# A change to a kernel

A Trainium2 kernel in raw Bass. Each change is traced through the code before it is run; then its result is given, and at the end why.

## The inputs

From the reference program:

~~~python
D_MODEL = 1024
BATCH = 1
SEQ = 512
DEPTH = 1
D_MIX = D_MODEL
D_A = D_MIX // 2
D_B = D_MIX - D_A
HEAD_A = 64
G_A = D_A // HEAD_A
HEAD_B = 64
H_B = D_B // HEAD_B
CHUNK = 128
DECAY_RANK = 64
ICLR_RANK = 64
LN_EPS = 1e-5
GN_EPS = 64e-5
ALPHA = (2 * DEPTH) ** 0.25
BETA = (8 * DEPTH) ** -0.25
N_COLS_A = 3 * D_A
N_COLS_B = 4 * D_B + DECAY_RANK + ICLR_RANK
N_COLS = N_COLS_A + N_COLS_B
DEPTH_2 = 2
N_MIXERS = 2
N_MLA = (DEPTH_2 + 1) // 2
N_HGRN = DEPTH_2 // 2
MLA_HEADS = 8
MLA_Q_LORA = 512
MLA_KV_LORA = 256
MLA_NOPE = 128
MLA_ROPE = 64
MLA_V = 128
ROPE_BASE = 10000.0
ATTN_BLOCK = 128
HGRN_HEADS = 8
HGRN_DK = D_MODEL // HGRN_HEADS
HGRN_DV = D_MODEL // HGRN_HEADS
HGRN_CHUNK = 32
D_FF = 4 * D_MODEL
EPS = 1e-6
_drawn_inputs = setup_inputs
def setup_inputs(seed=0):
    out = dict(first_inputs(seed))
    for name, value in second_inputs(seed + 1).items():
        if name != "x":
            out[name + "_2"] = value
    return out
def setup_inputs(seed=0):
    import zlib
    import numpy as np
    out = dict(_drawn_inputs(seed))
    spreads = {}
    factors = {'ln_v_g': 7.281,
     'ln_v_b': 28.845,
     'gn_g': 4.516,
     'gn_b': 3.895,
     'hgrn_lb_logits_2': 8.0,
     'b_spatial': 3.641}
    for name, (base, spread) in spreads.items():
        noise = np.random.default_rng([zlib.crc32(name.encode()), seed]).standard_normal(out[name].shape)
        drawn = base * np.exp(spread * noise) if base else spread * noise
        out[name] = __import__('jax').numpy.asarray(drawn.astype(out[name].dtype))
    for name, factor in factors.items():
        out[name] = (out[name] * factor).astype(out[name].dtype)
    return out
~~~

## The kernel

This version passes the check below. Parts that the changes do not touch are left out, as marked.

~~~python
from contextlib import ExitStack
import numpy as np
import concourse.bass as bass
from concourse import mybir
F32 = mybir.dt.float32
F32R = mybir.dt.float32r
I32 = mybir.dt.int32
ALU = mybir.AluOpType
ACT = mybir.ActivationFunctionType
AX = mybir.AxisListType.X
P = 128
def block_kernel(nc, x, c, w_ada, b_ada, w_in, mu_b, ln_v_g, ln_v_b, w_spatial, b_spatial, w0, w_up, a0, a_up,
# ... lines 13 to 15 left out
    T, D = x.shape[1], x.shape[2]
    KT = D // P
    TT = T // P
# ... lines 19 to 37 left out
    with ctx:
# ... lines 39 to 49 left out
        XH = at("resid", 24, [P, KT, T])
        AH = at("act_high", 40, [P, KT, T], F32R)
        AL = at("act_low", 56, [P, KT, T], F32R)
        M = at("mix_out", 72, [P, KT, T])
# ... lines 54 to 60 left out
        IDENT = at("ident", 138.5, [P, P])
# ... lines 62 to 64 left out
        SMALL = at("small", 140.375, [P, 96])
        CST = at("consts", 140.75, [P, 8])
# ... lines 67 to 74 left out
        U = at("u_act", 141, [P, JA, T])
# ... lines 76 to 85 left out
        CS = at("decay_sum", 149, [P, JA, T])
# ... lines 87 to 104 left out
        S = at("state", 113.25, [P, JA, CH])
# ... lines 106 to 180 left out
        OTOK = at("out_tok", 88, [P, TT, D])
        DIAG = at("rstd_diag", 134, [P, TT, P])
        DEVC = at("dev_cols", 140.5, [P, TT])
        RSTDC = at("rstd_cols", 140.53125, [P, TT])
        PREC = at("pre_cols", 140.5625, [P, TT])
        PRES = at("pre_scales", 140.59375, [P, TT])
        PB = [ctx.enter_context(nc.psum_tensor(f"bank{n}", [P, 512], F32)) for n in range(8)]
        rows, col_of = [], {}
        for name, src, n in (("gains", norm_gains.rearrange("l a (k p) -> (l a k) p", p=P), 8 * KT),
                             ("b_ada", b_ada.rearrange("(k p) -> k p", p=P), 3 * KT),
                             ("mu", mu_b.rearrange("(k p) -> k p", p=P), 17),
                             ("lb", hgrn_lb.rearrange("l (k p) -> (l k) p", p=P), 2 * HEADS),
                             ("ln_g", ln_g.rearrange("(k p) -> k p", p=P), KT),
                             ("ln_b", ln_b.rearrange("(k p) -> k p", p=P), KT),
# ... lines 195 to 211 left out
        def col(name, j=0, n=1, p0=0, p1=P):
            return COL[p0:p1, col_of[name] + j:col_of[name] + j + n]
        def gain(layer, which, k, n=1):
# ... lines 215 to 228 left out
        HALF = [slice(0, T // 2), slice(T // 2, T)]
        HALF_T = TT // 2
        SPLIT = 3
        WHOLE = KT - SPLIT
        OUTB = [PB[6], PB[7], PB[0], PB[1]]
# ... lines 234 to 293 left out
        mx_out, resid_ready = sem("mx_out"), sem("resid_ready")
        m_relu, m_hid, m_hidlo = sem("m_relu"), sem("m_hid"), sem("m_hidlo")
        nm_dev, pre_sq, gained = sem("nm_dev"), sem("pre_sq"), sem("gained")
# ... lines 297 to 301 left out
        g_dec, g_qdec, g_rstd, g_scaled, g_back = (sem("g_" + n) for n in ("dec", "qdec", "rstd", "scaled", "back"))
        half_done = sem("half_done")
        hf_sum, hf_stat, hf_dev, hf_diag, hf_rep = (sem("hf_" + n) for n in ("sum", "stat", "dev", "diag", "rep"))
        out_h = sem("out_h")
        out_t, out_r, stored = sem("out_t"), sem("out_r"), sem("stored")
# ... lines 307 to 323 left out
        def add_tile_squares(engine, use, src=M):
# ... lines 325 to 360 left out
        def _(sp):
            sp.dma_start(CSIL[:, 0:KT], c.rearrange("a (p j) -> (a p) j", j=KT)).then_inc(c_loaded, 16)
            for n in range(4):
                sp.dma_start(ADA[n % 4][:, :, :], ada_v[:, :, n * T:(n + 1) * T]).then_inc(ada_loaded[n % 4], 16)
            sp.dma_start(XTOK[:, :, :], x[0].rearrange("(t p) d -> p t d", p=P)).then_inc(x_loaded, 16)
            for j in range(2):
                sp.dma_start(WR[:, j, :, :], w_in_v[:, :, j * P:(j + 1) * P]).then_inc(w_loaded[j], 16)
            def load(c0, src, r=0, kt=8, m=P):
                if c0 >= 2:
                    sp.wait_ge(w_lo, c0 - 1 + r)
                sp.dma_start(WR[:, c0 % 2, 0:kt, 0:m], src).then_inc(w_loaded[c0 % 2], 16)
            for n in range(2, B0):
                load(A0 + n, w_in_v[:, :, n * P:(n + 1) * P])
                if n == 3:
                    sp.wait_ge(act_lo, 1)
                    sp.dma_start(ADA[0][:, :, :], ada_v[:, :, 4 * T:5 * T]).then_inc(ada_loaded[0], 16)
                elif n in (5, 6):
                    sp.wait_ge(ada_part, 5)
                    ks = slice((n - 5) * 4, (n - 4) * 4)
                    sp.dma_start(ADA[0][:, ks, :], ada_v[:, ks, 5 * T:6 * T]).then_inc(ada_loaded[0], 16)
            for n, m in enumerate(MIXES):
                load(B0 + n, w_in_v[:, :, (B0 + m) * P:(B0 + m + 1) * P])
            with sp.Fori(0, KT // 2) as i:
# ... lines 384 to 388 left out
            for g in range(VGRP):
                sp.wait_ge(w_lo, H0 + g - 1)
                for k in range(KVL):
                    sp.dma_start(WR[:, (H0 + g) % 2, k * 4:k * 4 + 4, :],
                                 ukv_v[:, k, :].rearrange("p (h a d) -> p h a d", a=2, d=P)[:, g * 4:g * 4 + 4, 1, :])\
                        .then_inc(w_loaded[(H0 + g) % 2], 16)
            def load_rope(n):
                sp.wait_ge(w_lo, rope_job(n) - 1)
                for h in range(2):
                    at0 = (n + h) * (NOPE + ROPE) + NOPE
                    sp.dma_start(WR[:, rope_job(n) % 2, 0:QL, h * ROPE:(h + 1) * ROPE],
# ... lines 400 to 406 left out
            with sp.Fori(0, KT // 2) as i:
                for s in range(2):
                    load(V0 + s, mla_o_v[:, :, bass.ds(i * 2 * P + s * P, P)], i * 2)
            def load_mlp(l, j0):
                with sp.Fori(0, NQ) as q:
                    with sp.Fori(0, KT // 2) as i:
                        for s in range(2):
                            load(j0 + s, w1_v[l][:, :, bass.ds(q * D + i * 2 * P + s * P, P)], q * 2 * KT + i * 2)
                    with sp.Fori(0, KT // 2) as i:
# ... lines 416 to 419 left out
            with sp.Fori(1, HEADS + 1) as h1:
                for j, part in enumerate((1, 0, 2, 3)):
                    load(G0 + j, hg_in_v[:, :, bass.ds(h1 * P + (part * D - P), P)], h1 * 4 - 4)
            with sp.Fori(0, KT // 2) as i:
                for s in range(2):
# ... lines 425 to 435 stand in the diff
            gp.memset(ONES[:, :], 1.0)
            gp.memset(IDENT[:, :], 0.0)
            gp.memset(BONES[:, :], 0.0)
            gp.memset(CST[:, 0:1], 1e-5)
            gp.memset(CST[:, 1:2], 1e-12)
            gp.memset(CST[:, 2:3], 64e-5)
            gp.memset(CST[:, 3:4], 1e-6)
            gp.memset(CST[:, 4:5], float(np.pi / 2))
            gp.memset(RSET[:, :], 1.0)
            gp.drain()
            gp.affine_select(out=IDENT[:, :], in_=IDENT[:, :], compare_op=ALU.not_equal, fill=1.0, base=0,
# ... lines 447 to 459 left out
            for name, src, n in rows:
                if name:
                    t, r = divmod(at_row, P)
                    gp.dma_start(ROWS[r:r + n, t, :], src).then_inc(par_loaded, 16)
# ... lines 464 to 469 left out
            def low_of_gained(norm, use):
                gp.wait_ge(act_lo, KT * USE[use] + 1)
                for k in range(1, KT):
                    gp.wait_ge(gained, KT * norm + k + 1)
# ... lines 474 to 481 left out
            def low_half(b, h):
                for k in range(KT):
                    n = (2 * b + h) * KT + k + 1
                    gp.wait_ge(gained, n + KT)
                    gp.wait_ge(act_hi, (USE[b] + h) * KT + k + 1)
                    gp.tensor_tensor(AL[:, k, HALF[h]], M[:, k, HALF[h]], AH[:, k, HALF[h]].bitcast(F32),
# ... lines 488 to 623 left out
        def _(pe):
# ... lines 625 to 640 left out
            def hold(*waits):
                waits = [(signal, pe.to_reg(n)) for signal, n in waits]
                pe.wait_ge(const_ready, 1)
                for signal, n in waits:
                    pe.wait_ge(signal, n)
# ... lines 646 to 899 left out
            def token_spread(b, h):
                pe.wait_ge(hf_diag, 2 * b + h + 1)
                pe.matmul(PB[3][:, HALF[h]], ONES[:, :],
                          DIAG[:, h * HALF_T:(h + 1) * HALF_T, :].rearrange("p t s -> p (t s)"),
                          start=True, stop=True).then_inc(hf_rep, 1)
            def tail(b, c0, fr, f0, n_act, hi, lo, ending=False):
# ... lines 906 to 910 left out
                for k in range(WHOLE, KT):
                    if k > WHOLE:
                        pe.wait_ge(fr, f0 + 3 + k - 1)
                    half_job(c0 + k, c0, tail_bank(c0, k, 1), 1, hi, lo, all_passes, last=lo,
                             hooks={2: lambda: token_stat(b, 0, n_act)} if k == WHOLE else None)                        .then_inc(job_done, 1)
# ... lines 916 to 965 left out
            pe.matmul(PB[3][:, :], ONES[:, :], M[:, KT - 1, :], start=False, stop=True).then_inc(ln_pe, 1)
# ... lines 967 to 969 left out
            def norm_sum(src=SQA, bank=2):
                norms[0] += 1
                pe.wait_ge(nm_dve, norms[0])
                pe.matmul(PB[bank][:, :], ONES[:, :], src[:, :], start=True, stop=True).then_inc(nm_pe, 1)
# ... lines 974 to 1003 left out
            def step(n, o):
# ... lines 1005 to 1013 left out
                def turn(q):
                    pe.wait_ge(h_pn, o * TT + q + 1)
                    for b in range(q + 1):
                        mm = pe.transpose(PB[4 + q % 2][:, b * P:(b + 1) * P], PRB[q][:, b * P:(b + 1) * P],
                                          IDENT[:, :])
                    mm.then_inc(h_pt, 1)
# ... lines 1020 to 1138 left out
            def hgrn(n, o, second=False):
# ... lines 1140 to 1192 left out
                def turn_outputs():
                    pe.wait_ge(g_scaled, o + 1)
                    for t in range(TT):
                        mm = pe.transpose(PB[5][:, t * P:(t + 1) * P], OTK[:, t, :], IDENT[:, :])
# ... lines 1197 to 1212 left out
            def turn_values(n, o):
                pe.wait_ge(free["g"], n * 4 + 5)
                for t in range(TT):
                    mm = pe.transpose(PB[7][:, t * P:(t + 1) * P], VF[:, t * P:(t + 1) * P], IDENT[:, :])
# ... lines 1217 to 1223 left out
            def third_job(k0, k1):
                wh, wl = SPARE[W0 + 2]
                pe.wait_ge(w_lo, W0 + 3)
                for k in range(k0, k1):
# ... lines 1228 to 1233 left out
            part(W0, (free["go"], 1), "hgrn_o", KT - 1, KT, HH, HL)
            part(W0 + 1, (free["go"], 2), "hgrn_o", KT - 1, KT, HH, HL)
            third_job(KT - 1, KT)
            whole_jobs(W0, free["go"], 0, HH, HL, first=3)
            tail(2, W0, free["go"], 0, squares_at(2), HH, HL)
# ... lines 1239 to 1262 stand in the diff
            act.activation(CSIL[:, KT:2 * KT], CSIL[:, 0:KT], ACT.Silu).then_inc(c_ready, 1)
            def high(c0, r=0, kt=8, m=P):
                act.wait_ge(w_loaded[c0 % 2], loads(c0) * 16 + r * 8)
                if c0 >= 2:
                    act.wait_ge(job_done, c0 - 1 + r)
                act.activation(WH[:, c0 % 2, 0:kt, 0:m], WR[:, c0 % 2, 0:kt, 0:m], ACT.Copy).then_inc(w_hi, 1)
            def x_evicted(k):
                act.wait_ge(x_turned, k + 1)
                act.activation(XH[:, k, :], PB[X_BANK[k]][:, :], ACT.Copy).then_inc(x_read, 1)
# ... lines 1272 to 1280 left out
            for k in range(KT):
                act.drain()
                act.activation(AH[:, k, :], XH[:, k, :], ACT.Identity, scale=MOD[:, KT + k:KT + k + 1],
# ... lines 1284 to 1305 left out
            act.activation(SMALL[:, 64:96], SMALL[:, 32:64], ACT.Sqrt, scale=1.0 / HB, bias=CST[:, 0:1])\
                .then_inc(v_sd, 1)
            flat = "p h s -> p (h s)"
            def prepare(k):
                t0 = bass.ds(k * CH, CH)
                act.activation(EL[:, :, :], CS[:, :, t0], ACT.Exp, scale=-KAPPA)
                act.activation(ENL[:, :, :], CS[:, :, t0], ACT.Exp, scale=KAPPA)
                act.activation(EX[:, :, :], SIG[:, :, t0], ACT.Exp, scale=-KAPPA)
                act.drain()
                act.sem_inc(ch_exp, 1)
            def shifted(n):
# ... lines 1317 to 1319 left out
                act.activation(PR[:, n % 2, 1:T + 1], PB[(B0 + n) % 2][:, :], ACT.Copy).then_inc(p_copied, 1)
                act.drain()
                act.sem_inc(free["b"], 1)
            for n in range(4 * JA + 1):
# ... lines 1324 to 1332 left out
                elif n == 8:
# ... lines 1334 to 1338 left out
                    act.activation(HST[:, :], PB[2][0:NH, :], ACT.Sqrt, bias=CST[0:NH, 1:2]).then_inc(hs_sd, 1)
# ... lines 1340 to 1343 left out
            def values(k):
                for half in range(2):
                    act.activation(VS[:, :, half * CH:(half + 1) * CH],
                                   RKVG[:, 2 * JA:3 * JA, bass.ds(k * CH, CH)], ACT.Copy)
                act.drain()
                act.sem_inc(ch_vs, 1)
            def step(k1, s1, k2, s2, k3, s3):
                if k1 is not None:
# ... lines 1352 to 1354 left out
                    for a in range(2):
                        rows_ = slice((1 - a) * CH, (2 - a) * CH)
                        act.activation(UV[s1][rows_, a::2, :],
                                       PB[6][rows_, :].rearrange("p (h d) -> p h d", d=HB)[:, a::2, :], ACT.Copy)
                    act.activation(BKT[s1][:, :, :].rearrange(flat), PB[5][:, :], ACT.Copy)
# ... lines 1360 to 1362 left out
                    act.activation(X1T[:, :, :].rearrange(flat), PB[2][:, 0:JA * CH], ACT.Copy).then_inc(pw_act, 1)
                    values(following(k1))
                if k2 is not None:
                    act.wait_ge(in_pe, k2 * 4 + 2)
                    act.activation(FMT[:, :, :].rearrange(flat), PB[5][:, 0:JA * CH], ACT.Copy)
                    act.activation(TDT[:, :, :].rearrange(flat), PB[6][:, 0:JA * CH], ACT.Copy)
                    act.drain()
                    act.sem_inc(in_act, 1)
                if k1 is not None:
                    act.wait_ge(mv_done, k1 + 1)
                    act.activation(ZS[s1][:, :, :].rearrange(flat), PB[0][:, 0:JA * CH], ACT.Copy).then_inc(mv_read, 1)
                if k1 is not None:
                    act.wait_ge(pw_pe, k1 * 4 + 2)
                    act.activation(X1T[:, :, :].rearrange(flat), PB[2][:, 0:JA * CH], ACT.Copy).then_inc(pw_act, 1)
                if k2 is not None:
                    act.wait_ge(in_pe, k2 * 4 + 3)
                    act.activation(F2[:, :, :].rearrange(flat), PB[5][:, 0:JA * CH], ACT.Copy).then_inc(in_act, 1)
                if k1 is not None:
                    act.wait_ge(pw_pe, k1 * 4 + 3)
                    act.activation(X1T[:, :, :].rearrange(flat), PB[2][:, 0:JA * CH], ACT.Copy).then_inc(pw_act, 1)
                if k3 is not None:
                    act.wait_ge(s_new, k3 + 2)
                    act.activation(YT[:, :, bass.ds(k3 * CH, CH)],
                                   PB[7][:, 0:JA * CH].rearrange("p (j t) -> p j t", j=JA), ACT.Copy)\
# ... lines 1387 to 1389 left out
            for k in range(JA):
                act.activation(AH[:, k, :], U[:, k, :], ACT.Copy).then_inc(act_hi, 1)
            high(O0 + 1)
            act.wait_ge(p_free, 2 + 4 * JA + 1)
            act.activation(RKVG[:, 3 * JA:4 * JA, :], RKVG[:, 3 * JA:4 * JA, :], ACT.Silu).then_inc(gn_act, 1)
            for j in range(JA):
                act.wait_ge(gn_dve, j + 1)
                act.activation(SQB[:, j, :], YT[:, j, :], ACT.Square).then_inc(gn_act, 1)
# ... lines 1398 to 1404 stand in the diff
            act.activation(HST[:, :], HST[:, :], ACT.Exp, scale=-0.5).then_inc(hs_sd, 1)
            for k in range(JA, KT):
                act.wait_ge(ob_ready, k - JA + 1)
                act.activation(AH[:, k, :], CS[:, k - JA, :], ACT.Copy).then_inc(act_hi, 1)
            act.wait_ge(act_lo, 8 * (USE["out"] + 1))
# ... lines 1410 to 1412 left out
            def square_centred(k):
# ... lines 1414 to 1417 left out
                act.activation(LNSQ[:, k, :], M[:, k, :], ACT.Square).then_inc(ln_sq, 1)
            for k in range(2, 6):
                high(O0 + k)
            for k in range(3):
                square_centred(k)
            high(O0 + 6)
# ... lines 1424 to 1430 stand in the diff
            high(I0 + 1)
            square_centred(KT - 1)
            act.wait_ge(ln_pe, 2)
            act.activation(R1[:, :], PB[3][:, :], ACT.Square, scale=1.0 / D).then_inc(ln_act, 1)
            act.wait_ge(ln_dve, 3)
            act.activation(R2[:, :], R2[:, :], ACT.Ln, bias=CST[:, 0:1])
            act.drain()
            act.activation(PB[5][:, :], R2[:, :], ACT.Exp, scale=-0.5).then_inc(ln_act, 1)
            norms, squares = [0], [0]
            def squares_of(src, n, ready, first):
                for k in range(n):
# ... lines 1442 to 1445 left out
                    act.activation(TMP[(squares[0] - 1) % 2][:, :], src[:, k, :], ACT.Square).then_inc(nm_act, 1)
            def rstd_of(n, dst, bank, eps=3):
                norms[0] += 1
                act.wait_ge(nm_pe, norms[0])
                act.activation(dst[:, :], PB[bank][:, :], ACT.Ln, scale=1.0 / n, bias=CST[:, eps:eps + 1])
                act.drain()
                act.activation(dst[:, :], dst[:, :], ACT.Exp, scale=-0.5).then_inc(nm_dev, 1)
            def pre_norm_of_mla():
                for k in range(KT):
                    act.wait_ge(resid_ready, k + 1)
                    act.activation(AH[:, k, :], M[:, k, :], ACT.Identity, scale=GLN[:, k:k + 1],
                                   bias=BLN[:, k:k + 1]).then_inc(act_hi, 1)
                    if k:
                        act.activation(LNSQ[:, k, :], M[:, k, :], ACT.Identity, scale=GLN[:, k:k + 1],
                                       bias=BLN[:, k:k + 1]).then_inc(gained, 1)
                for k in range(KT):
                    act.wait_ge(act_lo, KT * USE["mla"] + k + 1)
                    act.activation(LNSQ[:, k, :], M[:, k, :], ACT.Square, scale=col("ln_g", k), bias=col("ln_b", k))\
# ... lines 1464 to 1467 left out
            def latent_high(k):
                g = col("q_norm", k) if k < QL else col("kv_norm", k - QL)
                act.activation(CQH[:, k, :], CQ[:, k, :], ACT.Copy, scale=g).then_inc(cqh_ready, 1)
# ... lines 1471 to 1479 left out
            act.activation(R3[:, :], PB[3][:, :], ACT.Ln, scale=1.0 / (KVL * P))
            act.activation(R1[:, :], PB[2][:, :], ACT.Ln, scale=1.0 / D, bias=CST[:, 3:4])
            act.drain()
            act.activation(R3[:, :], R3[:, :], ACT.Exp, scale=-0.5).then_inc(nm_dev, 1)
            act.activation(R1[:, :], R1[:, :], ACT.Exp, scale=-0.5).then_inc(nm_dev, 1)
# ... lines 1485 to 1501 left out
            def values_copied(g):
                for t in range(TT):
# ... lines 1504 to 1507 left out
                    act.activation(VALL[:, t, g * 4 * P:(g + 1) * 4 * P], PB[4 + t][:, :], ACT.Copy).then_inc(g_vc, 1)
# ... lines 1509 to 1512 left out
            act.activation(RQ, PB[2][:, 0:TT], ACT.Sqrt, scale=1.0 / (QL * P)).then_inc(nm_dev, 1)
            act.sem_inc(h_q, 1)
            values_copied(1)
            def high_spare(c):
                act.wait_ge(w_loaded[c % 2], loads(c) * 16)
                act.activation(SPARE[c][0][:, :, :], WR[:, c % 2, :, :], ACT.Copy).then_inc(w_hi, 1)
            def step(n, o):
# ... lines 1520 to 1526 left out
                def turned(q):
                    act.wait_ge(h_pt, o * TT + q + 1)
                    act.activation(PT[:, q % 2, 0:q + 1, :].rearrange("p b s -> p (b s)"),
                                   PB[4 + q % 2][:, 0:(q + 1) * P], ACT.Copy).then_inc(h_ptr, 1)
# ... lines 1531 to 1549 left out
                if n is not None:
                    c = nope_job(n)
                    act.wait_ge(job_done, c + 1)
                    act.activation(QN[n % 2][:, :], PB[c % 2][:, :], ACT.Copy).then_inc(h_q, 1)
# ... lines 1554 to 1559 left out
                if n is not None:
# ... lines 1561 to 1566 left out
                    act.activation(KN[n % 2][:, :], PB[c % 2][:, :], ACT.Copy).then_inc(h_q, 1)
# ... lines 1568 to 1571 left out
                if o is not None:
                    act.wait_ge(h_o, o + 1)
                    act.activation(AH[:, o:o + 1, :], PB[6][:, :].rearrange("p (a t) -> p a t", a=1), ACT.Copy)\
                        .then_inc(act_hi, 1)
            mla_pipeline(step)
            def high_x(c, c0, done=None):
# ... lines 1578 to 1580 left out
                act.activation(weights(c, c0)[0][:, :, :], WR[:, c % 2, :, :], ACT.Copy).then_inc(w_hi, 1)
            outs = [0]
            def square_out(k, cols, bank=None):
                squares[0] += 1
                outs[0] += 1
                act.wait_ge(mx_out, outs[0])
# ... lines 1587 to 1592 stand in the diff
                def dev(h):
                    act.wait_ge(hf_stat, 2 * b + h + 1)
                    ts = slice(h * HALF_T, (h + 1) * HALF_T)
                    if not scaled:
                        act.activation(DEVC[:, ts], PB[2][:, ts], ACT.Sqrt, scale=1.0 / D, bias=CST[:, 3:4])
                    else:
                        for t in range(h * HALF_T, (h + 1) * HALF_T):
                            act.activation(DEVC[:, t:t + 1], PB[2][:, t:t + 1], ACT.Sqrt, scale=PRES[:, t:t + 1],
# ... lines 1601 to 1609 stand in the diff
                            .then_inc(gained, 1)
                        act.activation(AH[:, k, HALF[h]], XH[:, k, HALF[h]], ACT.Copy, scale=gain(*gains, k))\
                            .then_inc(act_hi, 1)
                for k in range(WHOLE):
                    if k == 0 and not prefetched:
                        high(c0 + 1)
                    if c0 + 2 in SPARE:
                        if k == WHOLE - 3:
                            high(c0 + WHOLE - 1)
                    elif 0 < k < WHOLE - 1:
                        high(c0 + 1 + k)
                    if k == WHOLE - 2:
                        high(c0 + WHOLE)
# ... lines 1623 to 1625 left out
                square_out(WHOLE, HALF[0], PB[5])
                if not last:
                    high_x(c0 + KT, c0)
                square_out(WHOLE + 1, HALF[0], PB[5])
                act.activation(DEVC[:, 0:1], CST[:, 3:4], ACT.Sqrt)
                square_out(WHOLE + 2, HALF[0])
                if not last:
                    high_x(c0 + KT + 1, c0, done=c0 + WHOLE)
                dev(0)
                spread(0, 0, 2)
                if not last:
                    high_x(c0 + KT + 2, c0, done=c0 + WHOLE + 1)
# ... lines 1638 to 1647 stand in the diff
                for k in range(KT):
                    act.wait_ge(act_lo, (USE[b] + 1) * KT + k + 1)
                    act.activation(M[:, k, :], XH[:, k, :], ACT.Square).then_inc(pre_sq, 1)
            boundary(0, V0, (0, 2))
            def mlp(l, j0):
# ... lines 1653 to 1691 left out
                boundary(1 + 2 * l, j0 + 2 * KT * NQ - KT, (1, 0) if l == 0 else None, scaled=True, prefetched=False)
# ... lines 1693 to 1696 left out
            def hgrn(n, o, second=False):
                if o is not None:
                    act.wait_ge(g_sc, o + 1)
                    act.activation(KDT[:, :, :].rearrange("p t d -> p (t d)"), PB[3][:, :], ACT.Copy)\
                        .then_inc(g_kt, 1)
                if n is not None:
# ... lines 1703 to 1707 left out
                    act.activation(TG[2][:, :], FG[:, :], ACT.Ln).then_inc(g_ln, 1)
# ... lines 1709 to 1721 left out
                act.preload_act_table_set("natural_log_exp_and_others")
                if n is not None:
                    act.wait_ge(g_diff, n + 1)
                    act.activation(QREL[:, :], LREL[:, :], ACT.Exp)
                    act.activation(KREL[:, :], LREL[:, :], ACT.Exp, scale=-1.0)
# ... lines 1727 to 1729 left out
                if o is not None:
# ... lines 1731 to 1735 left out
                    act.activation(OST[:, 1, :], OST[:, 0, :], ACT.Ln, scale=1.0 / P, bias=CST[:, 3:4])
                    act.drain()
                    act.activation(OST[:, 2, :], OST[:, 1, :], ACT.Exp, scale=-0.5).then_inc(g_rstd, 1)
# ... lines 1739 to 1745 left out
                if n is not None:
                    act.wait_ge(g_vt, n + 1 + VGRP * (TT - 1))
                    act.activation(VG[:, :, :].rearrange("p t d -> p (t d)"), PB[7][:, :], ACT.Copy)\
# ... lines 1749 to 1751 left out
                if o is not None:
                    act.wait_ge(g_fin, o + 1)
                    act.activation(HH[:, bass.ds(o, 1), :], OG[:, :].rearrange("p (a t) -> p a t", a=1), ACT.Copy)\
                        .then_inc(act_hi, 1)
            hgrn(0, None)
            hgrn(1, 0, second=True)
            with act.Fori(2, HEADS) as h:
                hgrn(h, h - 1)
            hgrn(None, HEADS - 1)
# ... lines 1761 to 1772 stand in the diff
                return ap.unsqueeze(2).broadcast_to([ap.shape[0], ap.shape[1], n])
            def bc1(ap, n):
                return ap.unsqueeze(1).broadcast_to([ap.shape[0], n, ap.shape[1]])
            def tt(out_, a, b, op):
                return dve.tensor_tensor(out_, a, b, op)
            def stt(out_, a, sc, b, op0, op1):
                return dve.scalar_tensor_tensor(out=out_, in0=a, scalar=sc, in1=b, op0=op0, op1=op1)
            def after(signal, n=1):
                dve.drain()
                dve.sem_inc(signal, n)
            MUL, ADD, SUB = ALU.mult, ALU.add, ALU.subtract
            dve.wait_ge(c_ready, 1)
            def weigh(n):
# ... lines 1786 to 1789 left out
                for j in range(KT):
# ... lines 1791 to 1793 left out
                    else:
                        if j % 2 == 0:
                            dve.drain()
                        stt(acc[:, :], w, cj, acc[:, :], MUL, ADD)
# ... lines 1798 to 1807 left out
            tt(MOD[:, 0:2 * KT], PB[6][:, 0:2 * KT], col("b_ada", 0, 2 * KT), ADD)
# ... lines 1809 to 1811 left out
            for k in range(KT):
                dve.wait_ge(x_read, k + 1)
                t = TMP[4 + k % 2]
                dve.tensor_scalar(t[:, :], XH[:, k, :], MOD[:, KT + k:KT + k + 1], MOD[:, k:k + 1], MUL, ADD)
# ... lines 1816 to 1821 left out
            tt(MOD[:, 2 * KT:3 * KT], PB[6][:, 2 * KT:3 * KT], col("b_ada", 2 * KT, KT), ADD).then_inc(mod_ready, 1)
            dve.tensor_scalar(XH[:, :, :], XH[:, :, :], ALPHA, None, MUL)
            dve.memset(PR[:, :, 0:1], 0.0)
            after(p_free, 2)
            def mix(n):
# ... lines 1827 to 1830 left out
                stt(WAD[:, :] if m == LOWR else RKVG[:, m, :], TMP[4 + s][:, :], col("mu", m), PR[:, s, 1:T + 1],
# ... lines 1832 to 1847 left out
            dve.tensor_reduce(SMALL[:, 32:64], VSQ[:, :, :], AX, ADD).then_inc(v_ms, 1)
# ... lines 1849 to 1924 left out
            def operands(k, slot):
                t0 = bass.ds(k * CH, CH)
                stt(AR[slot][:, :, 0:CH], KKN[:, :, t0], -1.0, EX[:, :, :], MUL, MUL)
                tt(AR[slot][:, :, CH:P], R_[:, :, t0], EL[:, :, :], MUL)
            def keys(k):
                t0 = bass.ds(k * CH, CH)
# ... lines 1931 to 1933 left out
            def copied(dst, bank, signal):
                dve.tensor_copy(dst[:, :, :].rearrange(flat), PB[bank][:, 0:JA * CH]).then_inc(signal, 1)
            def added(dst, bank, plus, signal):
                tt(dst[:, :, :].rearrange(flat), PB[bank][:, 0:JA * CH], plus[:, :, :].rearrange(flat), ADD)\
                    .then_inc(signal, 1)
# ... lines 1939 to 2018 left out
            def low_out(k):
                src = U[:, k, :] if k < JA else CS[:, k - JA, :]
                dve.wait_ge(act_hi, 8 * USE["out"] + k + 1)
                tt(AL[:, k, :], src, AH[:, k, :].bitcast(F32), SUB).then_inc(act_lo, 1)
# ... lines 2023 to 2026 left out
            for j in range(JA):
                stt(YT[:, j, :], PB[2 + j][:, :], -1.0 / HB, YT[:, j, :], MUL, ADD).then_inc(gn_dve, 1)
# ... lines 2029 to 2057 left out
            tt(GLN, col("ln_g", 0, KT), gain(0, 0, 0, KT), MUL)
            tt(BLN, col("ln_b", 0, KT), gain(0, 0, 0, KT), MUL)
            for k in range(PILOT):
                out_tile(k)
            tt(SQA[:, :], M[:, 0, :], M[:, 1, :], ADD)
# ... lines 2063 to 2065 left out
            for k in (3, 4):
                centred(XH[:, k, :])
            dve.drain()
            out_tile(3)
            for k in range(3):
                centred(M[:, k, :]).then_inc(ln_sub, 1)
            for k in range(5, KT):
                centred(XH[:, k, :])
# ... lines 2074 to 2090 left out
            def less_mean(k):
                stt(M[:, k, :], PB[3][:, :], -1.0 / D, M[:, k, :], MUL, ADD)
            dve.wait_ge(ln_act, 1)
            dve.wait_ge(ln_pe, 3)
            stt(R2[:, :], PB[4][:, :], 1.0 / D, R1[:, :], MUL, SUB)
# ... lines 2096 to 2100 left out
            for k in range(KT):
                tt(M[:, k, :], M[:, k, :], PB[5][:, :], MUL).then_inc(resid_ready, 1)
# ... lines 2103 to 2108 left out
                if k == 0:
                    dve.tensor_scalar(LNSQ[:, 0, :], M[:, 0, :], GLN[:, 0:1], BLN[:, 0:1], MUL, ADD)\
                        .then_inc(gained, 1)
                    dve.drain()
            def residual(k):
                dve.tensor_scalar(XH[:, k, :], M[:, k, :], col("ln_g", k), col("ln_b", k), MUL, ADD)
            squares, devs = [0], [0]
            def rstd_ready():
                devs[0] += 1
# ... lines 2118 to 2123 stand in the diff
                    outs[0] += 1
                    if adding:
                        tt(M[:, k, cols], bank[:, cols], M[:, k, cols], ADD)
                    else:
                        dve.tensor_copy(M[:, k, cols], bank[:, cols])
# ... lines 2129 to 2140 left out
                def rstd(h):
                    ts = slice(h * HALF_T, (h + 1) * HALF_T)
                    squares[0] += 1
                    dve.wait_ge(hf_dev, 2 * b + h + 1)
                    dve.sem_inc(nm_sq, 1)
                    dve.reciprocal(RSTDC[:, ts], DEVC[:, ts])
                    dve.drain()
                    if adding:
                        tt(RSTDC[:, ts], RSTDC[:, ts], PREC[:, ts], MUL)
                        dve.drain()
                    for t in range(h * HALF_T, (h + 1) * HALF_T):
                        dve.tensor_scalar(DIAG[:, t, :], IDENT[:, :], RSTDC[:, t:t + 1], None, MUL)
                    after(hf_diag)
                    dve.wait_ge(hf_rep, 2 * b + h + 1)
                def residual(h, k0, k1):
                    for k in range(k0, k1 + 1):
                        if k < k1:
                            tt(PB[4][:, HALF[k % 2]], M[:, k, HALF[h]], PB[3][:, HALF[h]], MUL)
                        if k > k0:
                            stt(XH[:, k - 1, HALF[h]], PB[4][:, HALF[(k - 1) % 2]], gain(layer, which, k - 1),
                                XH[:, k - 1, HALF[h]], MUL, ADD)
                        dve.drain()
                        if k > k0:
                            dve.sem_inc(resid_ready, 1)
                for k in range(WHOLE):
# ... lines 2166 to 2169 left out
                for k in range(WHOLE, KT):
                    dve.wait_ge(half_done, SPLIT * b + k - WHOLE + 1)
                    evict(k, HALF[0], tail_bank(c0, k, 0))
                    if k == WHOLE:
                        add_square(whole)
                    if k < KT - 1:
                        add_square(HALF[0], bank=PB[5])
                    if k == KT - 2:
                        dve.sem_inc(hf_sum, 1)
                rstd(0)
# ... lines 2180 to 2186 stand in the diff
                add_square(HALF[1], bank=PB[5])
# ... lines 2188 to 2193 stand in the diff
                hf, rows = ROPE // 2, src.shape[0]
                for r in range(0, rows, ROPE):
                    tt(b[r:r + hf, :], src[r + hf:r + ROPE, :], SIN[r + hf:r + ROPE, :], MUL)
                    tt(b[r + hf:r + ROPE, :], src[r:r + hf, :], SIN[r:r + hf, :], MUL)
                tt(a[0:rows, :], src, COS[0:rows, :], MUL)
# ... lines 2199 to 2206 left out
            def latent_square(j):
# ... lines 2208 to 2210 left out
                if j in (0, KVL):
                    stt(total[:, :], R2[:, :], float(QL if j else KVL), t[:, :], MUL, ADD).then_inc(nm_sq, 1)
# ... lines 2213 to 2222 left out
            def latent_low(j):
                k = LAT[j]
                dve.wait_ge(cqh_ready, j + 1)
                stt(CQL[:, k, :], CQ[:, k, :], col("q_norm", k) if k < QL else col("kv_norm", k - QL),
# ... lines 2227 to 2291 left out
            def step(n, o):
                def row_max(q):
# ... lines 2294 to 2300 left out
                    tt(SMALL[:, 8 + q:9 + q], SMALL[:, q:q + 1], RQN[:, q:q + 1], MUL).then_inc(h_mx, 1)
# ... lines 2302 to 2405 left out
            def hgrn(n, o, second=False):
                def scaled(j, dst):
# ... lines 2408 to 2430 left out
                def states(k0, k1):
                    for k in range(k0, k1):
# ... lines 2433 to 2436 left out
                        else:
                            stt(ST[:, k + 1, :], ST[:, k, :], EBL[:, k:k + 1], ps, MUL, ADD).then_inc(g_st, 1)
# ... lines 2439 to 2442 left out
                if n is not None:
# ... lines 2444 to 2450 left out
                    if o is not None:
                        scaled(1, TG[1])
                if o is not None:
                    states(BEFORE, T // HC - 1)
                if n is not None:
# ... lines 2456 to 2459 left out
                    if o is not None:
                        scaled(2, VF)
# ... lines 2462 to 2468 left out
                if o is not None:
                    dve.wait_ge(g_gate, o + 1)
                    if n is not None:
                        scaled(3, TG[3])
                    dve.wait_ge(g_back, o + 1)
                    stt(OG[:, :], PB[5][:, :], col("o_norm"), GG[:, :], MUL, MUL)
# ... lines 2475 to 2482 left out
            hgrn(0, None)
            hgrn(1, 0, second=True)
            with dve.Fori(2, HEADS) as h:
                hgrn(h, h - 1)
            hgrn(None, HEADS - 1)
# ... lines 2488 to 2497 stand in the diff
       'mla_w_in_2', 'mla_q_norm_2', 'mla_kv_norm_2', 'mla_w_uq_2', 'mla_w_ukv_2', 'mla_w_o_2', 'hgrn_w_in_2',
       'hgrn_lb_logits_2', 'hgrn_o_norm_2', 'hgrn_w_o_2', 'mlp_w1_2', 'mlp_w2_2']
def kernel(**inputs):
    import concourse.bacc as bacc
    from concourse.bass_utils import run_bass_kernel_spmd
# ... lines 2503 to 2513 left out
~~~

## The check

Each version is built for the chip and then run in the instruction-level simulator with its race detector on. The run must end, and the outputs must be finite and agree with the reference within bounds. A version can fail by a data race, a semaphore race, a deadlock, NaN or inf, wrong values, a read of memory that it has not written, or a refusal by the build. The simulator fills memory that was never written with NaN and refuses most reads of bytes that still belong to an earlier tile.

## Change 1, to the kernel above

~~~diff
--- before.py
+++ after.py
@@ -425,11 +425,17 @@
                     load(W0 + s, hg_o_v[:, :, bass.ds(i * 2 * P + s * P, P)], i * 2)
             load_mlp(1, E0)
             out_v = out[0].rearrange("(t p) d -> p t d", p=P)
-            for h in range(2):
-                for a in range(2):
-                    sp.wait_ge((out_h, out_r)[a], HALF_T * (h + 1))
-                    sp.dma_start(out_v[:, HALF_T * h:HALF_T * (h + 1), a * T:(a + 1) * T],
-                                 OTOK[:, HALF_T * h:HALF_T * (h + 1), a * T:(a + 1) * T]).then_inc(stored, 16)
+            def store(h, a):
+                sp.dma_start(out_v[:, HALF_T * h:HALF_T * (h + 1), a * T:(a + 1) * T],
+                             OTOK[:, HALF_T * h:HALF_T * (h + 1), a * T:(a + 1) * T]).then_inc(stored, 16)
+            sp.wait_ge(out_h, HALF_T)
+            store(0, 0)
+            sp.wait_ge(out_h, 2 * HALF_T)
+            store(1, 0)
+            sp.wait_ge(out_r, 3 * HALF_T)
+            store(0, 1)
+            sp.wait_ge(out_h, 3 * HALF_T)
+            store(1, 1)
             sp.wait_ge(stored, 64)
         @block.gpsimd
         def _(gp):
@@ -1239,24 +1245,29 @@
             head(2, W0, free["go"], 0, squares_at(2))
             mlp(1, E0, W0, free["go"], 0)
             tail(3, NJ - KT, f_dn[1], LAST_DN, squares_at(3), HH, HL)
-            def turn_out(h, k0, k1):
-                for k in range(k0, k1):
-                    pe.wait_ge(resid_ready, (2 * 3 + h + 1) * KT + k + 1)
+            def turn(src, h, k0, banks, scaled=False):
+                for k in range(k0, k0 + KT // 2):
+                    if scaled:
+                        pe.wait_ge(gained, (1 + 2 * 3) * KT + k + 1)
                     for t in range(HALF_T):
-                        mm = pe.transpose(OUTB[2 * (k // 4) + t][:, (k % 4) * P:(k % 4 + 1) * P],
-                                          XH[:, k, (HALF_T * h + t) * P:(HALF_T * h + t + 1) * P], IDENT[:, :])
+                        mm = pe.transpose(banks[t][:, (k % 4) * P:(k % 4 + 1) * P],
+                                          src[:, k, (HALF_T * h + t) * P:(HALF_T * h + t + 1) * P], IDENT[:, :])
                 mm.then_inc(out_t, 1)
             pe.wait_ge(f_dn[1], LAST_DN + 11)
-            turn_out(0, 0, 4)
+            pe.wait_ge(resid_ready, (2 * 3 + 1) * KT + KT // 2)
+            turn(XH, 0, 0, OUTB[0:2])
             token_sum(3, 1)
             token_stat(3, 1, squares_at(3) + 3)
             pe.wait_ge(f_dn[1], LAST_DN + 13)
-            turn_out(0, 4, KT)
-            token_spread(3, 1)
+            turn(XH, 1, 0, OUTB[2:4])
+            pe.wait_ge(hf_dev, 2 * 3 + 2)
+            turn(XH, 1, 4, (PB[5], PB[2]))
             pe.wait_ge(out_h, HALF_T)
-            turn_out(1, 0, 4)
+            turn(M, 1, 0, OUTB[0:2], scaled=True)
             pe.wait_ge(out_r, HALF_T)
-            turn_out(1, 4, KT)
+            turn(M, 1, 4, OUTB[2:4], scaled=True)
+            pe.wait_ge(resid_ready, (2 * 3 + 2) * KT)
+            turn(XH, 0, 4, PB[3:5])
         @block.scalar
         def _(act):
             act.wait_ge(c_loaded, 16)
@@ -1398,7 +1409,7 @@
             act.drain()
             for j in range(JA):
                 act.activation(GNG[:, j, :], RKVG[:, 3 * JA + j, :], ACT.Copy, scale=col("gn_g", j)).then_inc(gn_act, 1)
-            act.activation(SMALL[:, 44:45], CST[:, 3:4], ACT.Ln)
+            act.preload_act_table_set("natural_log_exp_and_others")
             act.wait_ge(gn_pe, 2)
             act.activation(HST[:, :], PB[6][0:NH, :], ACT.Ln, scale=1.0 / HB, bias=CST[0:NH, 2:3])
             act.drain()
@@ -1424,7 +1435,6 @@
             square_centred(3)
             high(O0 + 7)
             square_centred(4)
-            act.activation(SMALL[:, 44:44 + TT], CST[:, 3:4].broadcast_to([P, TT]), ACT.Ln)
             square_centred(5)
             high(I0)
             square_centred(6)
@@ -1587,6 +1597,10 @@
                 act.wait_ge(nm_sq, squares[0] + (0 if bank is None else 1))
                 dst = TMP[(squares[0] - 1) % 2] if bank is None else bank
                 act.activation(dst[:, cols], M[:, k, cols], ACT.Square).then_inc(nm_act, 1)
+            def turned_out(t0, a, n, banks, signal):
+                act.wait_ge(out_t, n)
+                for t in range(HALF_T):
+                    act.activation(OTOK[:, t0 + t, a * T:(a + 1) * T], banks[t][:, :], ACT.Copy).then_inc(signal, 1)
             def boundary(b, c0, gains, scaled=False, prefetched=True):
                 whole = slice(0, T)
                 last = gains is None
@@ -1601,9 +1615,13 @@
                                            bias=CST[:, 3:4])
                     act.drain()
                     act.sem_inc(hf_dev, 1)
+                def gained_out(k0, k1):
+                    for k in range(k0, k1):
+                        act.activation(M[:, k, HALF[1]], M[:, k, HALF[1]], ACT.Copy, scale=col("gains", 7 * KT + k))\
+                            .then_inc(gained, 1)
                 def spread(h, k0, k1):
                     if last:
-                        return
+                        return gained_out(k0, min(k1, WHOLE))
                     for k in range(k0, k1):
                         act.wait_ge(resid_ready, (2 * b + h + 1) * KT + k + 1)
                         act.activation(M[:, k, HALF[h]], XH[:, k, HALF[h]], ACT.Copy, scale=gain(*gains, k))\
@@ -1638,10 +1656,20 @@
                 spread(0, 2, 4)
                 square_out(WHOLE, HALF[1], PB[5])
                 spread(0, 4, KT)
+                if last:
+                    gained_out(WHOLE, WHOLE + 1)
                 square_out(WHOLE + 1, HALF[1], PB[5])
+                if last:
+                    gained_out(WHOLE + 1, WHOLE + 2)
                 square_out(WHOLE + 2, HALF[1])
+                if last:
+                    gained_out(WHOLE + 2, KT)
+                    turned_out(0, 0, 1, OUTB[0:2], out_h)
                 dev(1)
                 if last:
+                    turned_out(HALF_T, 0, 2, OUTB[2:4], out_r)
+                    turned_out(HALF_T, 1, 3, (PB[5], PB[2]), out_r)
+                    turned_out(0, 1, 6, PB[3:5], out_r)
                     return
                 spread(1, 0, KT)
                 high_x(c0 + KT + 3, c0, done=c0 + KT - 1)
@@ -1761,12 +1789,6 @@
             high_spare(W0 + 3)
             boundary(2, W0, (1, 2))
             mlp(1, E0)
-            for h in range(2):
-                for a in range(2):
-                    act.wait_ge(out_t, 2 * h + a + 1)
-                    for t in range(HALF_T if h == 0 else 1):
-                        act.activation(OTOK[:, HALF_T * h + t, a * T:(a + 1) * T], OUTB[2 * a + t][:, :], ACT.Copy)\
-                            .then_inc(out_h if a == 0 else out_r, 1)
         @block.vector
         def _(dve):
             def bc(ap, n):
@@ -2118,6 +2140,7 @@
                 dve.wait_ge(nm_dev, devs[0])
             outs = [0]
             def boundary(b, c0, fr, layer, which, adding=False):
+                last = b == 3
                 whole = slice(0, T)
                 inner = HALF_T * P
                 def evict(k, cols, bank):
@@ -2180,7 +2203,8 @@
                 residual(0, 0, 4)
                 dve.wait_ge(job_done, c0 + WHOLE + 1)
                 evict(WHOLE, HALF[1], tail_bank(c0, WHOLE, 1))
-                residual(0, 4, KT)
+                if not last:
+                    residual(0, 4, KT)
                 add_square(HALF[1], bank=PB[5])
                 dve.wait_ge(job_done, c0 + KT - 1)
                 evict(KT - 2, HALF[1], tail_bank(c0, KT - 2, 1))
@@ -2188,6 +2212,9 @@
                 dve.sem_inc(hf_sum, 1)
                 dve.wait_ge(job_done, c0 + KT)
                 evict(KT - 1, HALF[1], tail_bank(c0, KT - 1, 1))
+                if last:
+                    residual(0, 4, KT)
+                    return
                 rstd(1)
                 residual(1, 0, KT)
             def rope(dst, src, a, b):
@@ -2488,10 +2515,18 @@
             dve.drain()
             boundary(2, W0, free["go"], 1, 1)
             mlp(1, E0)
+            dve.wait_ge(hf_dev, 2 * 3 + 2)
+            dve.reciprocal(RSTDC[:, HALF_T:TT], DEVC[:, HALF_T:TT])
+            dve.drain()
+            tt(RSTDC[:, HALF_T:TT], RSTDC[:, HALF_T:TT], PREC[:, HALF_T:TT], MUL)
+            dve.drain()
             for a in range(2):
-                dve.wait_ge(out_t, 2 + a + 1)
-                dve.tensor_copy(OTOK[:, TT - 1, a * T:(a + 1) * T], OUTB[2 * a + 1][:, :])\
-                    .then_inc(out_h if a == 0 else out_r, 1)
+                dve.wait_ge(out_t, 4 + a)
+                dve.wait_ge(out_r, HALF_T * (a + 1))
+                for t in range(HALF_T):
+                    o = OTOK[:, HALF_T + t, a * T:(a + 1) * T]
+                    stt(o, OUTB[2 * a + t][:, :], RSTDC[:, HALF_T + t:HALF_T + t + 1], o, MUL, ADD)\
+                        .then_inc(out_h, 1)
     return nc
 INS = ['x', 'c', 'w_ada', 'b_ada', 'w_in', 'mu_b', 'ln_v_g', 'ln_v_b', 'w_spatial', 'b_spatial', 'w0', 'w_up', 'a0',
        'a_up', 'k_k', 'k_a', 'r_k', 'gn_g', 'gn_b', 'w_out', 'ln_g', 'ln_b', 'positions_2', 'norm_gains_2',
~~~

### Trace

1. The hunks in order.
 - SP: four stores with explicit thresholds on `out_h` and `out_r`.
 - PE: `turn` replaces `turn_out`; six turns into OUTB (PB6, PB7, PB0, PB1), PB5/PB2 and PB3/PB4; `token_spread(3, 1)` goes.
 - ACT: one dummy Ln into SMALL column 44 becomes a table preload; a second dummy into SMALL 44:48 goes.
 - ACT: `turned_out` and `gained_out` are new; `spread` calls `gained_out` when last; the closing evictions move into the boundary.
 - DVE: in boundary 3 `residual(0, 4, KT)` moves behind the last evict; `rstd(1)` and `residual(1, ...)` go.
 - DVE: the ending forms RSTDC for half 1 and runs four `stt` into OTOK.

2. Constants: T=512, KT=8, TT=4, HALF_T=2, WHOLE=5. The old result for half 1 was XH + M·rstd·gain. The new one transposes XH into OTOK, transposes M·gain, and adds it times RSTDC. After a transpose the partition is the token, and RSTDC holds token p of tile t in column t, so a [P,1] scalar at `HALF_T + t` is right. The old `rstd` multiplied by PREC when adding; the new ending does too, with a drain after the reciprocal and after the multiply. Column `7 * KT + k` of "(l a k)" is l=1, a=3. The body of `gain` and the MLP's call of the DVE boundary are left out; layer 1's last norm fits.

3. Does `gained` count right? The MLA pre-norm gives 8 (k=0 by DVE, seven by ACT). Boundaries 0, 1 and 2 have gains and give 16 each: 8+48=56. Boundary 3 gives 57 to 64 in k order: `spread(0,0,2)` gives k 0,1; `(0,2,4)` gives 2,3; `(0,4,KT)` becomes `gained_out(4, 5)`; then 5, 6, 7 singly. PE waits for `(1 + 2 * 3) * KT + k + 1`, 57 for k=0, 61 for k=4, 64 for k=7. Exact.

4. Can `gained_out` overwrite M half 1 before another reader has it? For k<5 the squares over the whole tile were taken by ACT earlier in the boundary. For k=5, 6 and 7 `square_out(k, HALF[1])` comes directly in front. ACT is strict FIFO by the Trainium skill, so that read is issued before the overwrite; for k=5, 6 and 7 no wait or explicit drain stands between the two. The write by DVE is covered by the `mx_out` wait in `square_out`. DVE's `residual(0, ...)` reads only HALF[0], bytes disjoint. GpSimd's `low_half` belongs to boundaries with a following layer. PE reads M half 1 only after `gained`.

5. Do PE's six turns find free banks? Turn 1 into PB6/PB7 keeps the `LAST_DN + 11` wait, and `resid_ready` 60 = 56 + the four of `residual(0, 0, 4)`. Turn 2 into PB0/PB1 keeps `LAST_DN + 13`, the same wait in front of the same banks as before; it reads XH half 1, last written at boundary 2, which `resid_ready` 60 covers, and nothing now rewrites it.

6. Turn 3 takes PB5 and PB2 after `hf_dev` 8. Boundaries 0 to 2 give 6, `dev(0)` 7, `dev(1)` 8. The increment follows an ACT drain, so the PB2 read is finished. PB5's ACT squares precede `dev(1)` on ACT, and DVE's PB5 `add_square` calls precede `hf_sum`, on which the token sums rest (body left out). DVE's add for KT-2 on PB5 stands before that `sem_inc(hf_sum, 1)`, and the square for KT-1 goes to TMP.

7. Turn 4 returns to PB6/PB7 after `out_h` 2, ACT's two copies of turn 1. Turn 5 returns to PB0/PB1 after `out_r` 2, ACT's copies of turn 2. Turn 6 takes PB3/PB4 after `resid_ready` 64. `residual(0, 4, KT)` runs k=4..8: the last trip does only the `stt` of tile 7, then `dve.drain()`, then the increment. That is the last use of PB3 and PB4, since half 1 no longer has a spread or a residual.

8. Now the consumers. `out_t` runs 1 to 6. ACT waits for 1, 2, 3, 6 and reads exactly those banks; DVE waits for 4 and 5 and reads OUTB[0:2] and OUTB[2:4]. The single increment on the last transpose covers the group, because matmuls complete in program order by the Trainium skill. The bank sets of ACT and DVE stay disjoint while both run: ACT has PB3/PB4 or PB5/PB2, DVE has PB6/PB7 or PB0/PB1.

9. OTOK rows 2 and 3: ACT writes the first half at `out_r` 2 and the second at `out_r` 4; DVE waits for `HALF_T * (a + 1)`, 2 then 4, before it reads and rewrites them. SP stores (0,0) at `out_h` 2, (1,0) at 4, (0,1) at `out_r` 6, (1,1) at `out_h` 6. Four stores of 16 give 64.

10. `out_h` has two incrementing engines. Can DVE meet the wait for 2? DVE increments only after `out_t` 4, and turn 4 is behind PE's wait for `out_h` 2, so ACT's two are first always. `out_r` is ACT's alone.

11. Does anything wait in a ring? ACT at `turned_out(0, 0, 1)` needs turn 1, which needs only DVE's earlier evicts and residuals. PE then needs `hf_sum` and the last squares, both issued before ACT's stop. `LAST_DN + 13` needs at most the last evict, which no longer waits behind `residual(0, 4, KT)`. ACT at turn 6 needs turns 4 and 5, fed by `gained`, `out_h` 2 and `out_r` 2, all ACT's earlier work, and DVE's `resid_ready` 64. The omitted `nm_sq` increment of `rstd(1)` came after the last square, so no waiter misses it.

12. Early OTOK write: OTOK spans 88 to 104 KiB and ACT now writes it before `dev(1)`, while PE may still be in `token_stat(3, 1)`. M ends at 88 and DIAG starts at 134. All weight and hidden reads precede turn 1 on PE. The place of TMP and of the square total is left out; no printed line puts either in that range.

13. Operand rules: `stt` has one PSUM input, one SBUF input and a [P,1] SBUF scalar, all at partition 0. ACT Copy with a [P,1] scale is the form `spread` uses. The preload call has the same name and set as in `hgrn`; by the Trainium skill that set holds exp and ln. SMALL 44:48 was written by the reduce and Sqrt over 32:64, so removing the dummies leaves no unwritten bytes. The inner `turn` in `step` is local and not shadowed.

14. The riskiest new access is PE's write into PB5/PB2, closed by `pe.wait_ge(hf_dev, 2 * 3 + 2)` together with the `hf_sum` order; next is the early OTOK write, closed for PE's weight and hidden reads by `out_t` 1. Neither breaks on the printed lines, and the forecast is a pass, with the unseen addresses as residual doubt.

Verdict before the run: it passes the check (chance of passing: 83 in 100).

### Result

The version passed the check.

## Why change 1 passed

A near version failed with a data race:

~~~text
RaceCondition: Single-core race (core 0)
READ(resid_52) without proper synchronization with prior op WRITE(resid_52) which is DVE instruction #1434, but this READ is only synchronized with DVE instructions through #1431.
Prior Instruction I-14413 : DVE TensorScalarPtr out=[dt.float32@resid_52_set+2048:[[4096, 128], [1, 256]]] in=[dt.float32@bank4_set:[[512, 128], [1, 256]], dt.float32@cols_70_set+60:[[192, 128], [1, 1]], dt.float32@resid_52_set+2048:[[4096, 128], [1, 256]]] op0=AluOpType.mult reverse0=False op1=AluOpType.add reverse1=False apply_transpose=False is_tensor_scalar_addr=False is_scalar_tensor_tensor=True is_tensor_tensor_scan=False negate_second_output=False 
[cut]
~~~

From that version to this one:

~~~diff
--- before.py
+++ after.py
@@ -1255,5 +1255,5 @@
                 mm.then_inc(out_t, 1)
             pe.wait_ge(f_dn[1], LAST_DN + 11)
-            pe.wait_ge(resid_ready, 2 * 3 * KT + KT // 2)
+            pe.wait_ge(resid_ready, (2 * 3 + 1) * KT + KT // 2)
             turn(XH, 0, 0, OUTB[0:2])
             token_sum(3, 1)
@@ -1267,5 +1267,5 @@
             pe.wait_ge(out_r, HALF_T)
             turn(M, 1, 4, OUTB[2:4], scaled=True)
-            pe.wait_ge(resid_ready, (2 * 3 + 1) * KT)
+            pe.wait_ge(resid_ready, (2 * 3 + 2) * KT)
             turn(XH, 0, 4, PB[3:5])
         @block.scalar
~~~

The version is most easily broken where PE transposes tiles 4 to 7 of XH's first half, because `residual(0, 4, KT)` now runs on DVE after the last evict. The line that keeps it right is `pe.wait_ge(resid_ready, (2 * 3 + 2) * KT)`.

The rule comes from the code's counts. The norm before boundary 0 gives `resid_ready` 8 and boundaries 0 to 2 give 16 each, so the signal stands at 56 when boundary 3 begins. `residual(0, 0, 4)` raises it to 60 and `residual(0, 4, KT)` to 64. The line waits for 64.

The near version waited for `(2 * 3 + 1) * KT`, which is 56 and is met before boundary 3 adds anything. Its message names a DVE write to `resid_52_set+2048` with rows of 4096 and runs of 256. Taken as elements, that is tile 4, first half, and `cols_70_set+60` is gain column 7·8+4, which agrees. The input `bank4_set` is the `stt` of `residual`. The write is thus the first `stt` of `residual(0, 4, KT)`. The reader is cut from the message; the only printed read of those bytes behind that write is PE's `turn(XH, 0, 4, PB[3:5])`, ordered with DVE only through #1431, short of #1434.

The other wait changed from 52 to 60. No printed message shows it failing by itself.

The trace in hindsight. Steps 5 and 7 decided it: 56 + 4 = 60 before the first turn, and 64 after tile 7's `stt`, drain and increment. Recounted, these hold, as do `gained` 57 to 64, `hf_dev` 8, `out_t` 6, `out_h` 6 and `out_r` 6. Step 13 is wrong in one detail: the Sqrt reads SMALL 32:64 and writes 64:96, so only the reduce wrote 44:48; its conclusion that no bytes are left unwritten still holds. In step 4 the square for k=5 is not directly in front of its overwrite, since `gained_out(4, 5)` stands between them, but the order it claims holds.

Step 14 named PB5/PB2 as riskiest; the near run broke at the wait of step 7 instead.

Left-out lines carried part of step 4 (the whole-tile squares, the `mx_out` order), step 6 (the token sums' body), step 11 (what meets `LAST_DN + 13`) and step 12 (where TMP and the square total lie). The pass settles these doubts for the simulator, the early OTOK write included; no chip run is shown.

To carry over. When a producer such as `residual(0, 4, KT)` is moved later and its reader waits on a running count, recount every earlier increment, the initial 8 included, and check that the threshold is reached only after the moved writes.
